# HGRN2 prompt scan moved from 64-step to 128-step blocks with a mid-block reference, and RMS-norm sums moved to float32r split matmuls

A Trainium2 kernel in Tile, reviewed for correctness before it was run.

## The reference

~~~python
import jax, jax.numpy as jnp
from jax import lax
import numpy as np
D_MODEL = 2048
BATCH = 1
SEQ = 256
DEPTH = 1
DEC_BATCH = 8
DEC_SEQ = 1
PAST_LEN = 2048
PAGE_SIZE = 128
D_CONV = D_MODEL // 2
CONV_WIDTH = 3
D_HGRN = D_MODEL // 2
HGRN_KDIM = 128
HGRN_HEADS = D_HGRN // HGRN_KDIM
HGRN_VDIM = D_HGRN // HGRN_HEADS
CHUNK = 64
D_FF = 4 * D_MODEL
EPS = 1e-6
IN_SIZES = (D_CONV, D_CONV, D_CONV, D_HGRN, D_HGRN, D_HGRN, D_HGRN, D_MODEL, D_MODEL)
N_IN = sum(IN_SIZES)
kernel_name = "hybrid_shortconv_hgrn2_gated_merge_step"
def rmsnorm(x, g):
    xf = x.astype(jnp.float32)
    y = xf * lax.rsqrt(jnp.mean(xf * xf, axis=-1, keepdims=True) + EPS)
    return (y * g.astype(jnp.float32)).astype(x.dtype)
def hgrn2_chunked(q, k, v, log_f, s0):
    bn, t, h, _ = q.shape
    dv = v.shape[-1]
    L = min(CHUNK, t)
    pad = (-t) % L
    def prep(a):
        a = jnp.pad(a.astype(jnp.float32), ((0, 0), (0, pad), (0, 0), (0, 0)))
        return a.reshape(bn, -1, L, h, a.shape[-1]).transpose(0, 3, 1, 2, 4)
    qc, kc, vc, lf = prep(q), prep(k), prep(v), prep(log_f)
    b = jnp.cumsum(lf, axis=3)
    q_in = qc * jnp.exp(b)
    k_in = kc * jnp.exp(-b)
    scores = jnp.einsum('bhnld,bhnsd->bhnls', q_in, k_in)
    causal = jnp.tril(jnp.ones((L, L), dtype=bool))
    scores = jnp.where(causal, scores, 0.0)
    o_intra = jnp.einsum('bhnls,bhnse->bhnle', scores, vc)
    b_last = b[:, :, :, -1:, :]
    k_end = kc * jnp.exp(b_last - b)
    delta = jnp.einsum('bhnld,bhnle->nbhde', k_end, vc)
    decay = jnp.exp(b_last[:, :, :, 0, :]).transpose(2, 0, 1, 3)
    def step(S, inp):
        dec, dl = inp
        return dec[..., None] * S + dl, S
    s_fin, s_starts = lax.scan(step, s0.astype(jnp.float32), (decay, delta))
    o_inter = jnp.einsum('bhnld,nbhde->bhnle', q_in, s_starts)
    o = (o_intra + o_inter).transpose(0, 2, 3, 1, 4).reshape(bn, -1, h, dv)[:, :t]
    return o, s_fin
def layer(x, conv_state, hgrn_state, lb, norm_mix, w_in, conv_w, onorm_g,
          w_branch_a, w_branch_b, w_out, norm_ffn, w_up, w_down):
    bn, t, _ = x.shape
    hx = rmsnorm(x, norm_mix)
    proj = hx @ w_in
    cuts = [int(c) for c in np.cumsum(IN_SIZES)[:-1]]
    hc, bg, cg, q, fz, iv, og, ga, gb = jnp.split(proj, cuts, axis=-1)
    u = cg * hc
    buf = jnp.concatenate([conv_state.astype(u.dtype), u], axis=1)
    conv = conv_w[0] * buf[:, :t] + conv_w[1] * buf[:, 1:t + 1] + conv_w[2] * buf[:, 2:t + 2]
    a = bg * conv
    new_conv = buf[:, t:]
    f = lb + (1.0 - lb) * jax.nn.sigmoid(fz.astype(jnp.float32))
    log_f = jnp.log(f)
    kk = 1.0 - f
    shp = (bn, t, HGRN_HEADS, HGRN_KDIM)
    o, s_new = hgrn2_chunked(jax.nn.silu(q).reshape(shp), kk.reshape(shp),
                             iv.reshape(bn, t, HGRN_HEADS, HGRN_VDIM), log_f.reshape(shp),
                             hgrn_state)
    o = rmsnorm(o.astype(x.dtype), onorm_g) * jax.nn.silu(og.reshape(bn, t, HGRN_HEADS, HGRN_VDIM))
    o = o.reshape(bn, t, D_HGRN)
    mix = jax.nn.sigmoid(ga) * (a @ w_branch_a) + jax.nn.sigmoid(gb) * (o @ w_branch_b)
    x = x + mix @ w_out
    h2 = rmsnorm(x, norm_ffn)
    x = x + jnp.square(jax.nn.relu(h2 @ w_up)) @ w_down
    return x, new_conv, s_new.astype(hgrn_state.dtype)
def setup_inputs(seed: int = 0) -> dict:
    key = jax.random.key(seed)
    ks = jax.random.split(key, 16)
    f32 = jnp.float32
    nrm = lambda k, s, sc: jax.random.normal(k, s, f32) * sc
    return {
        "x_prompt": nrm(ks[0], (BATCH, SEQ, D_MODEL), 1.0),
        "x_sample": nrm(ks[1], (DEC_BATCH, DEC_SEQ, D_MODEL), 1.0),
        "state_conv": nrm(ks[2], (DEPTH, DEC_BATCH, CONV_WIDTH - 1, D_CONV), 1.0),
        "state_hgrn": nrm(ks[3], (DEPTH, DEC_BATCH, HGRN_HEADS, HGRN_KDIM, HGRN_VDIM), 1.0),
        "norm_mix": 1.0 + nrm(ks[4], (DEPTH, D_MODEL), 0.02),
        "w_in": nrm(ks[5], (DEPTH, D_MODEL, N_IN), D_MODEL ** -0.5),
        "conv_w": nrm(ks[6], (DEPTH, CONV_WIDTH, D_CONV), CONV_WIDTH ** -0.5),
        "lb_logits": nrm(ks[7], (DEPTH + 1, D_HGRN), 0.1),
        "onorm_g": 1.0 + nrm(ks[8], (DEPTH, HGRN_VDIM), 0.02),
        "w_branch_a": nrm(ks[9], (DEPTH, D_CONV, D_MODEL), D_CONV ** -0.5),
        "w_branch_b": nrm(ks[10], (DEPTH, D_HGRN, D_MODEL), D_HGRN ** -0.5),
        "w_out": nrm(ks[11], (DEPTH, D_MODEL, D_MODEL), D_MODEL ** -0.5),
        "norm_ffn": 1.0 + nrm(ks[12], (DEPTH, D_MODEL), 0.02),
        "w_up": nrm(ks[13], (DEPTH, D_MODEL, D_FF), D_MODEL ** -0.5),
        "w_down": nrm(ks[14], (DEPTH, D_FF, D_MODEL), D_FF ** -0.5),
        "norm_final": 1.0 + nrm(ks[15], (D_MODEL,), 0.02),
    }
def reference(x_prompt, x_sample, state_conv, state_hgrn, norm_mix, w_in, conv_w,
              lb_logits, onorm_g, w_branch_a, w_branch_b, w_out, norm_ffn, w_up,
              w_down, norm_final):
    lb_all = jnp.cumsum(jax.nn.softmax(lb_logits.astype(jnp.float32), axis=0), axis=0)
    yp, ys = x_prompt, x_sample
    conv_p, hgrn_p, conv_s, hgrn_s = [], [], [], []
    for l in range(DEPTH):
        params = (lb_all[l], norm_mix[l], w_in[l], conv_w[l], onorm_g[l], w_branch_a[l],
                  w_branch_b[l], w_out[l], norm_ffn[l], w_up[l], w_down[l])
        zc = jnp.zeros((yp.shape[0], CONV_WIDTH - 1, D_CONV), yp.dtype)
        zh = jnp.zeros((yp.shape[0], HGRN_HEADS, HGRN_KDIM, HGRN_VDIM), yp.dtype)
        yp, c, s = layer(yp, zc, zh, *params)
        conv_p.append(c)
        hgrn_p.append(s)
        ys, c, s = layer(ys, state_conv[l], state_hgrn[l], *params)
        conv_s.append(c)
        hgrn_s.append(s)
    yp = rmsnorm(yp, norm_final)
    ys = rmsnorm(ys, norm_final)
    return (yp, ys, jnp.stack(conv_p), jnp.stack(hgrn_p), jnp.stack(conv_s), jnp.stack(hgrn_s))
_drawn_inputs = setup_inputs
def setup_inputs(seed=0):
    import zlib
    import numpy as np
    out = dict(_drawn_inputs(seed))
    spreads = {}
    factors = {'onorm_g': 8.0, 'norm_ffn': 3.444, 'norm_final': 2.743}
    for name, (base, spread) in spreads.items():
        noise = np.random.default_rng([zlib.crc32(name.encode()), seed]).standard_normal(out[name].shape)
        drawn = base * np.exp(spread * noise) if base else spread * noise
        out[name] = __import__('jax').numpy.asarray(drawn.astype(out[name].dtype))
    for name, factor in factors.items():
        out[name] = (out[name] * factor).astype(out[name].dtype)
    return out
~~~

## The kernel before

This version passed the check below.

~~~python
from contextlib import ExitStack
import concourse.bass as bass
import concourse.tile as tile
from concourse import bass_utils, mybir
from concourse.masks import make_identity
from concourse._compat import with_exitstack
F32 = mybir.dt.float32
F32R = mybir.dt.float32r
U32 = mybir.dt.uint32
AF = mybir.ActivationFunctionType
ALU = mybir.AluOpType
AX = mybir.AxisListType
P = 128
TP = 256
TS = 8
T = TP + TS
NK = 16
NC_ = 8
NH = 8
NFF = 64
NQ = 4
CH = 64
EPS = 1e-6
HC, BG, CG, QQ, FZ, IV, OG, GA, GB = 0, 8, 16, 24, 32, 40, 48, 56, 72
NH2 = NH // 2
PAIR = [[b + 2 * j + i for b in (QQ, FZ, IV, OG) for i in range(2)] for j in range(NH2)]
HEAD = PAIR[0][:4]
REST = [m for m in range(88) if m not in HEAD]
C_NMIX, C_NFFN, C_NFIN, C_CW, C_LB, C_ON = 0, 16, 32, 48, 72, 88
N_PAR = 89
@with_exitstack
def hybrid_step(ctx: ExitStack, tc: tile.TileContext, x, par, sconv, shg, w_hd, w_in, w_br, w_out, w_up, w_dn,
                y, nconv_p, nhg_p, nconv_s, nhg_s):
    nc = tc.nc
    PS = bass.MemoryType.PSUM
    const = ctx.enter_context(tc.tile_pool(name="const", bufs=1))
    wraw = ctx.enter_context(tc.tile_pool(name="wraw", bufs=2))
    wsp = ctx.enter_context(tc.tile_pool(name="wsp", bufs=4))
    act = ctx.enter_context(tc.tile_pool(name="act", bufs=32))
    actx = ExitStack()
    aop = actx.enter_context(tc.tile_pool(name="aop", bufs=32, side="right"))
    tmp = ctx.enter_context(tc.tile_pool(name="tmp", bufs=8))
    acc = ctx.enter_context(tc.tile_pool(name="acc", bufs=5, space=PS))
    mps = ctx.enter_context(tc.tile_pool(name="mps", bufs=3, space=PS))
    dram = ctx.enter_context(tc.tile_pool(name="dram", bufs=1, space=bass.MemoryType.DRAM))
    def part(pool, tag, name, at=320 - T):
        return pool.tile([P, 320], F32R, tag=tag, name=name)[:, at:at + T]
    def split(src, hi, lo):
        nc.scalar.copy(hi, src)
        nc.vector.tensor_tensor(lo, src, hi.bitcast(F32), op=ALU.subtract)
    const.tile([P, 24], F32, name="pad_const")
    raws = [wraw]
    def fetch_w(src):
        pool = raws.pop(0)
        raws.append(pool)
        w = pool.tile([P, 2048], F32, tag="w", name="w")
        nc.sync.dma_start(w, src)
        return w
    def split_w(w, h):
        hi = wsp.tile([P, 8, P], F32R, tag="hi", name="whi")
        lo = wsp.tile([P, 8, P], F32R, tag="lo", name="wlo")
        split(w[:, h * 1024:(h + 1) * 1024].rearrange("p (k c) -> p k c", c=P), hi, lo)
        return [(hi[:, k], lo[:, k]) for k in range(8)]
    def load_w(src):
        w = fetch_w(src)
        return split_w(w, 0) + split_w(w, 1)
    def gemm(ps, wk, xs, ks=None):
        n = len(wk)
        for k in ks or range(n):
            (wh, wl), (xh, xl) = wk[k], xs[k]
            nc.tensor.matmul(ps, wh, xh, start=(k == 0), stop=False)
            nc.tensor.matmul(ps, wh, xl, start=False, stop=False)
            nc.tensor.matmul(ps, wl, xh, start=False, stop=(k == n - 1))
    def acc_tile(name):
        return acc.tile([P, 512], F32, tag="acc", name=name)[:, :T]
    def t264(name):
        return tmp.tile([P, T], F32, tag="t", name=name)
    ones = const.tile([P, P], F32, name="ones")
    nc.vector.memset(ones, 1.0)
    eps = const.tile([P, 1], F32, name="eps")
    nc.vector.memset(eps, EPS)
    warm = const.tile([P, 1], F32, name="warm")
    nc.scalar.activation(warm, eps, AF.Sqrt)
    wps = mps.tile([P, 512], F32, tag="m", name="wps")
    for _ in range(10):
        nc.tensor.matmul(wps[:, :P], ones, ones, start=True, stop=True)
    NB = T // 3
    def sumsq(ps, ss, start, stop):
        for b in range(3):
            nc.tensor.matmul(ps[:NB, b:b + 1], ss[:, b * NB:(b + 1) * NB], ones[:, 0:1],
                             start=(start and b == 0), stop=(stop and b == 2))
    def rstd_diag(ps, n, name):
        r = const.tile([NB, 3], F32, name="r_" + name)
        nc.vector.tensor_scalar(r, ps[:NB, 0:3], 1.0 / n, EPS, op0=ALU.mult, op1=ALU.add)
        nc.vector.reciprocal(r, r)
        nc.scalar.activation(r, r, AF.Sqrt)
        dg = const.tile([NB, 3, NB], F32, tag="dg", name="dg_" + name)
        nc.vector.tensor_tensor(dg, ident[:NB, 0:NB].unsqueeze(1).broadcast_to([NB, 3, NB]),
                                r.unsqueeze(2).broadcast_to([NB, 3, NB]), op=ALU.mult)
        return dg
    def rstd_bcast(dg, name):
        bps = mps.tile([P, 512], F32, tag="m", name="bps_" + name)[:, :T]
        nc.tensor.matmul(bps, ones[:NB], dg.rearrange("p b t -> p (b t)"), start=True, stop=True)
        return bps
    pt = const.tile([P, N_PAR], F32, name="pt")
    xg = []
    ss1 = const.tile([P, T], F32, tag="ss", name="ss1")
    p0 = ExitStack()
    xp = p0.enter_context(tc.tile_pool(name="xp", bufs=1))
    xsq = xp.tile([P, 4, T], F32, name="xsq")
    hps = [acc_tile(f"hd{i}") for i in range(4)]
    xts, wts = [], []
    for g in range(4):
        xts.append(xp.tile([P, 4, T], F32, name=f"xt{g}"))
        wts.append(xp.tile([P, 4, 512], F32, name=f"wt{g}"))
    with tc.high_priority():
        nc.scalar.dma_start(pt, par)
        for j in range(4):
            nc.sync.dma_start(wts[0][:, j:j + 1], w_hd[0][:, j:j + 1])
            nc.scalar.dma_start(xts[0][:, j:j + 1], x[:, j:j + 1, :])
        for g in range(1, 4):
            for j0 in (0, 2):
                nc.sync.dma_start(wts[g][:, j0:j0 + 2], w_hd[g][:, j0:j0 + 2])
                nc.sync.dma_start(xts[g][:, j0:j0 + 2], x[:, 4 * g + j0:4 * g + j0 + 2, :])
    for g in range(4):
        xt, w = xts[g], wts[g]
        whi = [wsp.tile([P, 2, 512], F32R, tag="hi", name="whi") for _ in range(2)]
        wlo = [wsp.tile([P, 2, 512], F32R, tag="lo", name="wlo") for _ in range(2)]
        for j in range(4):
            k = 4 * g + j
            gk = pt[:, C_NMIX + k:C_NMIX + k + 1]
            hi = part(act, "xg", f"xgh{k}")
            lo = part(act, "xg", f"xgl{k}")
            wh, wl = whi[j // 2][:, j % 2], wlo[j // 2][:, j % 2]
            if g == 0:
                (nc.vector.tensor_copy if k == 0 else nc.scalar.copy)(wh, w[:, j])
                nc.scalar.activation(hi, xt[:, j], AF.Copy, scale=gk)
                nc.vector.tensor_tensor(wl, w[:, j], wh.bitcast(F32), op=ALU.subtract)
            else:
                if j % 2 == 0:
                    split(w[:, j:j + 2], whi[j // 2], wlo[j // 2])
                nc.scalar.activation(hi, xt[:, j], AF.Copy, scale=gk)
            nc.vector.scalar_tensor_tensor(lo, xt[:, j], gk, hi.bitcast(F32), op0=ALU.mult, op1=ALU.subtract)
            xg.append((hi, lo))
            for a, b, st, sp in ((wh, hi, k == 0, False), (wl, hi, False, False), (wh, lo, False, k == NK - 1)):
                for i in range(4):
                    nc.tensor.matmul(hps[i], a[:, i * P:(i + 1) * P], b, start=st, stop=sp)
        if g == 0:
            nc.scalar.activation(xsq, xt, AF.Square)
        else:
            sq = xp.tile([P, 4, T], F32, tag="xsq2", name="sq", bufs=2)
            nc.scalar.activation(sq, xt, AF.Square)
            nc.vector.tensor_tensor(xsq, xsq, sq, op=ALU.add)
    nc.vector.tensor_tensor(xsq[:, 0:2], xsq[:, 0:2], xsq[:, 2:4], op=ALU.add)
    nc.vector.tensor_tensor(ss1, xsq[:, 0], xsq[:, 1], op=ALU.add)
    p0.close()
    ident = const.tile([P, P], F32, name="ident")
    make_identity(nc, ident)
    cmask = const.tile([P, 2, P], F32, name="cmask")
    nc.gpsimd.memset(cmask, 1.0)
    nc.gpsimd.affine_select(out=cmask, in_=cmask, compare_op=ALU.is_ge, fill=0.0, base=0,
                            pattern=[[0, 2], [1, P]], channel_multiplier=-1)
    nc.gpsimd.memset(cmask[0:CH, :, CH:P], 0.0)
    smask = const.tile([P, TP], F32, name="smask")
    nc.gpsimd.memset(smask, 1.0)
    nc.gpsimd.memset(smask.rearrange("p (n l) -> p n l", l=CH)[:, :, 0:1], 0.0)
    rstd1 = const.tile([P, T], F32, tag="rstd", name="rstd1")
    ao = {}
    hctx = ExitStack()
    hp = hctx.enter_context(tc.tile_pool(name="hp", bufs=1))
    def pair_tile(name, tag=None, bufs=1, w=T):
        return hp.tile([P, 2, w], F32, tag=tag or name, name=name, bufs=bufs)
    def kend_home(name):
        return hp.tile([P, 12 * CH], F32, tag="kend", name=name)
    scm = [hp.tile([P, 2, P], F32, name=f"scm{i}") for i in range(2)]
    for t in scm:
        nc.gpsimd.memset(t, 0.0)
    sc = hp.tile([P, NC_, TS, 2], F32, name="sc")
    nc.gpsimd.dma_start(out=sc, in_=sconv)
    ncp = hp.tile([P, NC_, 2], F32, name="ncp")
    ncs = hp.tile([P, NC_, TS, 2], F32, name="ncs")
    ub = [hp.tile([P, 2 + TP], F32, name=f"ub{i}") for i in range(2)]
    us = [hp.tile([P, TS, 3], F32, name=f"us{i}") for i in range(2)]
    for u in ub:
        nc.gpsimd.memset(u[:, 0:2], 0.0)
    def hgrn(j, q, fz, iv, og):
        st = {}
        def s0():
            st["kk"] = pair_tile("kk", w=TP)
            sig = kend_home("sig")[:, :2 * T].rearrange("p (a t) -> p a t", a=2)
            nc.scalar.activation(sig, q, AF.Sigmoid)
            nc.scalar.activation(fz, fz, AF.Sigmoid)
            nc.vector.tensor_tensor(q, q, sig, op=ALU.mult)
            for i in range(2):
                h = 2 * j + i
                nc.vector.tensor_scalar(fz[:, i], fz[:, i], oml[:, h:h + 1], lb[:, h:h + 1],
                                        op0=ALU.mult, op1=ALU.add)
            nc.gpsimd.tensor_scalar(st["kk"], fz[:, :, :TP], -1.0, 1.0, op0=ALU.mult, op1=ALU.add)
            st["gs"] = hp.tile([P, 2, 2, TS], F32, tag="gs", name="gs")
            nc.gpsimd.tensor_copy(out=st["gs"][:, 0], in_=fz[:, :, TP:])
            nc.gpsimd.tensor_copy(out=st["gs"][:, 1], in_=q[:, :, TP:])
        def s1():
            sig = kend_home("sig")[:, :2 * T].rearrange("p (a t) -> p a t", a=2)
            nc.scalar.activation(sig, og, AF.Sigmoid)
            nc.vector.tensor_tensor(og, og, sig, op=ALU.mult)
            st["lf"] = pair_tile("lf", tag="eb", w=TP)
            nc.scalar.activation(st["lf"], fz[:, :, :TP], AF.Ln)
        def s1p():
            st["gsps"] = mps.tile([P, 512], F32, tag="m", name="gsps")
            nc.tensor.transpose(out=st["gsps"][:32, :P], in_=st["gs"].rearrange("p a b c -> p (a b c)"),
                                identity=ident)
        def s2():
            gsT = hp.tile([32, P], F32, tag="gsT", name="gsT")
            nc.scalar.copy(gsT, st["gsps"][:32, :P])
            scr = st["scr"] = dram.tile([2, 2, TS, P], F32, name=f"scr{j}")
            nc.sync.dma_start(scr.rearrange("a b c d -> (a b c) d"), gsT)
            fl = lambda a: a.rearrange("p a t -> p (a t)")
            b = fl(pair_tile("b"))[:, :2 * TP]
            for i in range(2):
                nc.vector.tensor_tensor_scan(b[:, i * TP:(i + 1) * TP], smask, st["lf"][:, i], initial=0.0,
                                             op0=ALU.mult, op1=ALU.add)
            st["kend"] = kend_home("kend").rearrange("p (n c l) -> p n c l", c=3, l=CH)
            kend = st["kend"][:, :, 0:3:2]
            b4 = b.rearrange("p (n c l) -> p n c l", c=2, l=CH)
            nc.vector.tensor_tensor(kend, b4[:, :, :, CH - 1:CH].broadcast_to([P, 4, 2, CH]), b4, op=ALU.subtract)
            st["b"] = b.rearrange("p (a t) -> p a t", a=2)
        def s_upd(i, ts):
            fb, qb, so = st["s", i]
            for t in ts:
                v = iv[:, i, TP + t:TP + t + 1]
                nc.vector.scalar_tensor_tensor(so[:, t], so[:, t], v, fb[:, t], op0=ALU.subtract, op1=ALU.mult)
                nc.scalar.activation(so[:, t], so[:, t], AF.Identity, bias=v)
        def s_out(i):
            fb, qb, so = st["s", i]
            nc.vector.tensor_tensor(qb, qb, so, op=ALU.mult)
            nc.sync.dma_start(nhg_s[2 * j + i], so)
        def s_red(i):
            nc.vector.tensor_reduce(out=st["o"][:, i, TP:], in_=st["s", i][1], axis=AX.X, op=ALU.add)
        def s3():
            for i in range(2):
                fb = hp.tile([P, TS, P], F32, tag="fb", name="fb", bufs=2)
                qb = hp.tile([P, TS, P], F32, tag="qb", name="qb", bufs=2)
                so = hp.tile([P, TS, P], F32, tag="so", name="so", bufs=2)
                nc.sync.dma_start(so, shg[2 * j + i])
                nc.sync.dma_start(fb, st["scr"][0, i].partition_broadcast(P))
                nc.sync.dma_start(qb, st["scr"][1, i].partition_broadcast(P))
                st["s", i] = fb, qb, so
            st["eb"], st["kin"] = pair_tile("eb", w=TP), pair_tile("kin")[:, :, :TP]
            kend = st["kend"][:, :, 0:3:2]
            nc.scalar.activation(kend, kend, AF.Exp)
            nc.scalar.activation(st["kin"], st["b"], AF.Exp, scale=-1.0)
            nc.scalar.activation(st["eb"], st["b"], AF.Exp)
        def s4():
            qin = st["qin"] = hp.tile([P, 2, 5, CH], F32, tag="qin", name="qin")
            kend, kin = st["kend"], st["kin"]
            eb4 = st["eb"].rearrange("p a (n l) -> p a n l", l=CH)
            blocks = lambda a: a.rearrange("p a (m c l) -> p (a m) c l", c=2, l=CH)
            nc.vector.tensor_tensor(kend[:, :, 0:3:2], kend[:, :, 0:3:2], blocks(st["kk"]), op=ALU.mult)
            nc.vector.tensor_tensor(kend[:, :, 1], kend[:, :, 0],
                                    blocks(st["eb"])[:, :, 1, CH - 1:CH].broadcast_to([P, 4, CH]), op=ALU.mult)
            nc.vector.tensor_tensor(kin, kin, st["kk"], op=ALU.mult)
            nc.vector.tensor_tensor(qin[:, :, 0:4].rearrange("p a n l -> p a (n l)"), q[:, :, :TP], st["eb"],
                                    op=ALU.mult)
            nc.vector.tensor_tensor(qin[:, :, 4], qin[:, :, 3],
                                    eb4[:, :, 2, CH - 1:CH].broadcast_to([P, 2, CH]), op=ALU.mult)
            d = st["d"] = hp.tile([P, 2, 1], F32, tag="d", name="d")
            nc.vector.tensor_tensor(d, eb4[:, :, 2, CH - 1:CH], eb4[:, :, 3, CH - 1:CH], op=ALU.mult)
        def s4p():
            for i in range(2):
                ps = mps.tile([P, 512], F32, tag="m", name="trps")
                p3 = ps.rearrange("p (a c) -> p a c", c=P)
                for blk in range(2):
                    r = slice(blk * P, (blk + 1) * P)
                    nc.tensor.transpose(out=p3[:, blk], in_=iv[:, i, r], identity=ident)
                    nc.tensor.transpose(out=p3[:, 2 + blk], identity=ident,
                                        in_=st["kend"][:, 2 * i + blk, 1:3].rearrange("p c l -> p (c l)"))
                st["trps", i] = p3
        def s5():
            for i in range(2):
                st["vk", i] = hp.tile([P, 4, P], F32, tag=f"vk{i}", name=f"vk{i}")
                nc.scalar.copy(st["vk", i], st["trps", i])
            s_upd(0, range(4))
        def sco(i):
            ps = mps.tile([P, 512], F32, tag="m", name="scps")
            p3 = st["scps", i] = ps[:, :3 * P].rearrange("p (a c) -> p a c", c=P)
            qin, kend = st["qin"], st["kend"]
            for blk in range(2):
                r = slice(blk * P, (blk + 1) * P)
                qb = qin[:, i, 2 * blk:2 * blk + 2].rearrange("p c l -> p (c l)")
                nc.tensor.matmul(p3[:, blk], st["kin"][:, i, r], qb, start=(blk == 0), stop=(blk == 1))
            for blk in range(2):
                nc.tensor.matmul(p3[:CH, 2, blk * CH:(blk + 1) * CH], kend[:, 2 * i + blk, 0],
                                 qin[:, i, 2 * blk + 1], start=(blk == 0), stop=(blk == 1))
            vk = st["vk", i]
            ps = mps.tile([P, 512], F32, tag="m", name="dlps")
            dl = st["dl", i] = ps[:, :2 * P].rearrange("p (a c) -> p a c", c=P)
            for blk in range(2):
                nc.tensor.matmul(dl[:, blk], vk[:, 2 + blk, :], vk[:, blk, :], start=(blk == 0), stop=(blk == 1))
        def sta(i):
            dl, sp = st["dl", i], st["scps", i]
            nc.vector.copy_predicated(scm[i], cmask.bitcast(U32), sp[:, 0:2])
            nc.scalar.copy(scm[i][:CH, :, CH:P], sp[:CH, 2].rearrange("p (b l) -> p b l", l=CH))
            S = st["S", i] = st["SS"][:, i]
            nc.vector.tensor_copy(S[:, 0], dl[:, 0])
            nc.vector.scalar_tensor_tensor(S[:, 1], S[:, 0], st["d"][:, i], dl[:, 1], op0=ALU.mult, op1=ALU.add)
        def s6():
            SS = pair_tile("S", tag="b").rearrange("p a t -> p (a t)")[:, :4 * P]
            st["SS"] = SS.rearrange("p (a n c) -> p a n c", a=2, n=2)
            sta(0)
            s_upd(0, range(4, 8))
        def s7():
            sta(1)
            s_upd(1, range(4))
        def s7p():
            for i in range(2):
                ps = st["ops", i] = mps.tile([P, 512], F32, tag="m", name="ops")
                for blk in range(2):
                    r = slice(blk * P, (blk + 1) * P)
                    nc.tensor.matmul(ps[:, r], st["vk", i][:, blk, :], scm[i][:, blk, :],
                                     start=(blk == 0), stop=False)
                nc.tensor.matmul(ps[:, P:2 * P].rearrange("p (c l) -> p c l", l=CH), st["S", i][:, 0],
                                 st["qin"][:, i, 2:5:2], start=False, stop=True)
        def s8():
            o = st["o"] = pair_tile("o", tag="kin")
            for i in range(2):
                nc.scalar.copy(o[:, i, :TP], st["ops", i][:, :TP])
            s_out(0)
            for i in range(2):
                nc.sync.dma_start(nhg_p[2 * j + i], st["S", i][:, 1])
        def s9():
            s_red(0)
            s_upd(1, range(4, 8))
            s_out(1)
        def s10():
            s_red(1)
            st["sq"] = kend_home("sq")[:, :2 * T].rearrange("p (a t) -> p a t", a=2)
            nc.scalar.activation(st["sq"], st["o"], AF.Square)
        def s10p():
            for i in range(2):
                ps = st["onps", i] = mps.tile([P, 512], F32, tag="m", name="onps")[:, :T]
                nc.tensor.matmul(ps, ones, st["sq"][:, i], start=True, stop=True)
        def s11():
            st["rs"] = pair_tile("rs", tag="b")
            for i in range(2):
                nc.scalar.activation(st["rs"][:, i], st["onps", i], AF.Ln, bias=eps, scale=1.0 / P)
        def s12():
            nc.scalar.activation(st["rs"], st["rs"], AF.Exp, scale=-0.5)
            nc.vector.tensor_tensor(og, og, st["o"], op=ALU.mult)
        def s13():
            nc.vector.scalar_tensor_tensor(og, og, pt[:, C_ON:C_ON + 1], st["rs"], op0=ALU.mult, op1=ALU.mult)
        def s14():
            for i in range(2):
                hi = part(aop, "ao", "oh", 0)
                lo = part(aop, "ao", "ol", 0)
                split(og[:, i], hi, lo)
                ao["o", 2 * j + i] = (hi, lo)
        return {0: (s0, None), 1: (s1, s1p), 2: (s2, None), 3: (s3, None), 4: (s4, s4p),
                5: (s5, lambda: sco(0)), 6: (s6, lambda: sco(1)), 7: (s7, s7p), 8: (s8, None),
                9: (s9, None), 10: (s10, s10p), 11: (s11, None), 12: (s12, None), 13: (s13, None), 14: (s14, None)}
    def conv_u(c, hc, cg):
        u, s = ub[c % 2], us[c % 2]
        nc.gpsimd.tensor_tensor(u[:, 2:], cg[:, :TP], hc[:, :TP], op=ALU.mult)
        nc.gpsimd.tensor_tensor(s[:, :, 2], cg[:, TP:], hc[:, TP:], op=ALU.mult)
        nc.gpsimd.tensor_copy(out=s[:, :, 0:2], in_=sc[:, c])
        nc.gpsimd.tensor_copy(out=ncp[:, c], in_=u[:, TP:])
        nc.gpsimd.tensor_copy(out=ncs[:, c], in_=s[:, :, 1:3])
    def conv(c, bg):
        u, s = ub[c % 2], us[c % 2]
        cw = [pt[:, C_CW + 3 * c + r:C_CW + 3 * c + r + 1] for r in range(3)]
        a = t264("conv_a")
        for dst, src in ((a[:, :TP], [u[:, r:r + TP] for r in range(3)]),
                         (a[:, TP:], [s[:, :, r] for r in range(3)])):
            nc.scalar.activation(dst, src[0], AF.Copy, scale=cw[0])
            for r in (1, 2):
                nc.vector.scalar_tensor_tensor(dst, src[r], cw[r], dst, op0=ALU.mult, op1=ALU.add)
        nc.vector.tensor_tensor(a, a, bg, op=ALU.mult)
        return a
    def conv_split(c, a):
        hi = part(aop, "ao", "ah", 0)
        lo = part(aop, "ao", "al", 0)
        split(a, hi, lo)
        ao["a", c] = (hi, lo)
    cv = [(n, b + c, c) for c in range(NC_) for n, b in (("hc", HC), ("bg", BG), ("cg", CG))]
    seq = []
    for j in range(NH2):
        seq += [("pair", m, j) for m in PAIR[j] if m not in HEAD] + (cv[4 * j:4 * j + 4] if j < 3 else cv[12:])
    seq += [("gate", b + m, m) for m in range(2) for b in (GA, GB)]
    todo, todo_pe = {}, {}
    pairs, convs, gate0 = {}, {}, []
    raw, wk = {}, {}
    late = [("pair", m, 0, hps[n]) for n, m in enumerate(HEAD)]
    def at(slot, f, pe=None):
        todo.setdefault(slot, []).append(f)
        if pe:
            todo_pe.setdefault(slot, []).append(pe)
    def evac(slot, kind, m, c, ps):
        if kind == "pair":
            if c not in pairs:
                pairs[c] = [pair_tile(n, bufs=2) for n in ("q", "fz", "iv", "og")]
            n = PAIR[c].index(m)
            out = pairs[c][n // 2][:, n % 2]
        else:
            out = t264(kind)
        nc.vector.tensor_tensor(out, ps, rstd1, op=ALU.mult)
        if kind == "pair":
            if m == PAIR[c][-1]:
                for d, (f, pe) in hgrn(c, *pairs[c]).items():
                    at(slot + d, f, pe)
        elif kind == "gate":
            gate0.append(out)
        else:
            convs[kind, c] = out
            if kind == "cg":
                at(slot, lambda: conv_u(c, convs["hc", c], convs["cg", c]))
                at(slot + 1, lambda: convs.update({c: conv(c, convs["bg", c])}))
                at(slot + 2, lambda: conv_split(c, convs[c]))
    def fetch(i):
        if i < len(seq):
            raw[i] = fetch_w(w_in[REST.index(seq[i][1])])
    def half(i, h):
        if i < len(seq):
            wk.setdefault(i, []).extend(split_w(raw[i], h))
    with tc.manual_schedule():
        for i in range(2):
            fetch(i)
        half(0, 0)
        half(0, 1)
        ps1 = mps.tile([P, 512], F32, tag="m", name="ps1")
        sumsq(ps1, ss1, True, True)
        dg1 = rstd_diag(ps1, 2048, "rstd1")
        for i in range(len(seq) + 1):
            fetch(i + 2)
            if i > 0:
                while late:
                    evac(i, *late.pop(0))
            half(i + 1, 0)
            half(i + 1, 1)
            for f in todo.pop(i, ()):
                f()
            if i == len(seq):
                break
            ps = acc_tile("proj")
            if i == 0:
                gemm(ps, wk[i], xg, range(8))
                nc.scalar.copy(rstd1, rstd_bcast(dg1, "rstd1"))
                gemm(ps, wk[i], xg, range(8, 16))
                lbx = const.tile([P, 2, NC_], F32, name="lbx")
                lbm = const.tile([P, NC_], F32, name="lbm")
                lb = const.tile([P, NC_], F32, name="lb")
                oml = const.tile([P, NC_], F32, name="oml")
                lg = pt[:, C_LB:C_LB + 16].rearrange("p (r c) -> p r c", r=2)
                nc.vector.tensor_tensor(lbm, lg[:, 0], lg[:, 1], op=ALU.max)
                for r in range(2):
                    nc.vector.tensor_tensor(lbx[:, r], lg[:, r], lbm, op=ALU.subtract)
                nc.scalar.activation(lbx, lbx, AF.Exp)
                nc.vector.tensor_tensor(lbm, lbx[:, 0], lbx[:, 1], op=ALU.add)
                nc.vector.reciprocal(lbm, lbm)
                nc.vector.tensor_tensor(lb, lbx[:, 0], lbm, op=ALU.mult)
                nc.vector.tensor_scalar(oml, lb, -1.0, 1.0, op0=ALU.mult, op1=ALU.add)
            else:
                gemm(ps, wk.pop(i), xg)
            late.append((*seq[i], ps))
            for f in todo_pe.pop(i, ()):
                f()
        assert not todo and not todo_pe
    nc.gpsimd.dma_start(out=nconv_p, in_=ncp)
    nc.gpsimd.dma_start(out=nconv_s, in_=ncs)
    hctx.close()
    def proj(m, out):
        ps = acc_tile(f"proj{m}")
        gemm(ps, load_w(w_in[REST.index(m)]), xg)
        nc.vector.tensor_tensor(out, ps, rstd1, op=ALU.mult)
    mx = ctx.enter_context(tc.tile_pool(name="mx", bufs=32))
    raws.append(ctx.enter_context(tc.tile_pool(name="wraw2", bufs=2)))
    mix = []
    for m in range(NK):
        sg = []
        for base in (GA, GB):
            if m < 2:
                t = gate0.pop(0)
            else:
                t = t264("gate")
                proj(base + m, t)
            nc.scalar.activation(t, t, AF.Sigmoid)
            sg.append(t)
        wk = load_w(w_br[m])
        for i, n in enumerate(("a", "o")):
            ps = acc_tile(f"br{m}{n}")
            gemm(ps, wk[8 * i:8 * i + 8], [ao[n, c] for c in range(8)])
            nc.vector.tensor_tensor(sg[i], sg[i], ps, op=ALU.mult)
        nc.vector.tensor_tensor(sg[0], sg[0], sg[1], op=ALU.add)
        hi = part(mx, "mx", "mxh")
        lo = part(mx, "mx", "mxl")
        split(sg[0], hi, lo)
        mix.append((hi, lo))
    actx.close()
    x2p = ctx.enter_context(tc.tile_pool(name="x2p", bufs=1))
    x2t = [x2p.tile([P, 4, T], F32, name=f"x2t{g}") for g in range(4)]
    x2, x2g = [], []
    ss2 = const.tile([P, T], F32, tag="ss", name="ss2")
    for m in range(NK):
        xr = t264("xr")
        nc.sync.dma_start(xr, x[:, m, :])
        wk = load_w(w_out[m])
        ps = acc_tile(f"wo{m}")
        gemm(ps, wk, mix)
        t = x2t[m // 4][:, m % 4]
        nc.vector.tensor_tensor(t, ps, xr, op=ALU.add)
        gk = pt[:, C_NFFN + m:C_NFFN + m + 1]
        hi = part(act, "xg", "x2h")
        lo = part(act, "xg", "x2l")
        nc.scalar.activation(hi, t, AF.Copy, scale=gk)
        nc.vector.scalar_tensor_tensor(lo, t, gk, hi.bitcast(F32), op0=ALU.mult, op1=ALU.subtract)
        if m == 0:
            nc.gpsimd.tensor_tensor(ss2, t, t, op=ALU.mult)
        else:
            sq = t264("sq2")
            nc.scalar.activation(sq, t, AF.Square)
            nc.gpsimd.tensor_tensor(ss2, ss2, sq, op=ALU.add)
        x2.append(t)
        x2g.append((hi, lo))
    ss3 = const.tile([P, T], F32, tag="ss", name="ss3")
    rstd2 = None
    for qd in range(NQ):
        hh = []
        for m in range(NK):
            wk = load_w(w_up[qd * NK + m])
            ps = acc_tile("up")
            gemm(ps, wk, x2g)
            if rstd2 is None:
                ps2 = mps.tile([P, 512], F32, tag="m", name="ps2")
                sumsq(ps2, ss2, True, True)
                rstd2 = const.tile([P, T], F32, tag="rstd", name="rstd2")
                nc.scalar.copy(rstd2, rstd_bcast(rstd_diag(ps2, 2048, "rstd2"), "rstd2"))
            t = t264("h")
            nc.vector.scalar_tensor_tensor(t, ps, 0.0, rstd2, op0=ALU.max, op1=ALU.mult)
            nc.scalar.activation(t, t, AF.Square)
            hi = part(mx, "mx", "hh")
            lo = part(mx, "mx", "hl")
            split(t, hi, lo)
            hh.append((hi, lo))
        for m in range(NK):
            wk = load_w(w_dn[qd, m])
            ps = acc_tile("dn")
            gemm(ps, wk, hh)
            nc.vector.tensor_tensor(x2[m], x2[m], ps, op=ALU.add)
            if qd < NQ - 1:
                continue
            if m == 0:
                nc.scalar.activation(ss3, x2[m], AF.Square)
            else:
                sq = t264("sq3")
                nc.scalar.activation(sq, x2[m], AF.Square)
                if m < NK - 1:
                    nc.vector.tensor_tensor(ss3, ss3, sq, op=ALU.add)
            if m < NK - 1:
                nc.scalar.activation(x2[m], x2[m], AF.Copy, scale=pt[:, C_NFIN + m:C_NFIN + m + 1])
            else:
                sumsq(ps3, sq, False, True)
            if m == NK - 2:
                ps3 = mps.tile([P, 512], F32, tag="m", name="ps_rstd3")
                sumsq(ps3, ss3, True, False)
    with tc.manual_schedule():
        bps = rstd_bcast(rstd_diag(ps3, 2048, "rstd3"), "rstd3")
        bp = bps.unsqueeze(1)
        for m, n in ((0, 2), (2, 2), (4, 4), (8, 4), (12, 3)):
            t = x2t[m // 4][:, m % 4:m % 4 + n]
            nc.vector.tensor_tensor(t, t, bp.broadcast_to([P, n, T]), op=ALU.mult)
            nc.sync.dma_start(y[:, m:m + n, :], t)
        nc.vector.scalar_tensor_tensor(x2[-1], x2[-1], pt[:, C_NFIN + 15:C_NFIN + 16], bps,
                                       op0=ALU.mult, op1=ALU.mult)
        nc.sync.dma_start(y[:, 15:16, :], x2t[3][:, 3:4])
_OUTS = [(P, NK, T), (P, NC_, 2), (NH, P, P), (P, NC_, TS, 2), (NH, P, TS, P)]
def kernel(**inputs):
    import numpy as _np
    import concourse.bacc as _bacc
    import concourse.tile as _tile
    from concourse import mybir as _mybir
    from concourse.bass_utils import run_bass_kernel_spmd as _run
    i = {k: _np.asarray(v) for k, v in inputs.items()}
    cols = lambda v: v.reshape(-1, P).T
    tiled = lambda w: w.reshape(w.shape[0] // P, P, w.shape[1] // P, P).transpose(2, 1, 0, 3)
    xa = _np.concatenate([i["x_prompt"][0], i["x_sample"][:, 0]], axis=0)
    wi = tiled(i["w_in"][0])
    wa, wb = tiled(i["w_branch_a"][0]), tiled(i["w_branch_b"][0])
    wd = i["w_down"][0].reshape(NQ, NK, P, NK, P).transpose(0, 3, 2, 1, 4)
    lay = {
        "x": xa.reshape(T, NK, P).transpose(2, 1, 0),
        "par": _np.concatenate([
            cols(i["norm_mix"][0]), cols(i["norm_ffn"][0]), cols(i["norm_final"]),
            i["conv_w"][0].reshape(3, NC_, P).transpose(2, 1, 0).reshape(P, -1),
            i["lb_logits"].reshape(2, NC_, P).transpose(2, 0, 1).reshape(P, -1),
            cols(i["onorm_g"][0])], axis=1),
        "sconv": i["state_conv"][0].reshape(TS, 2, NC_, P).transpose(3, 2, 0, 1),
        "shg": i["state_hgrn"][0].transpose(1, 3, 0, 2),
        "w_hd": wi[HEAD].reshape(4, P, 4, 4, P).transpose(2, 1, 3, 0, 4).reshape(4, P, 4, 512),
        "w_in": wi[REST].reshape(84, P, 2048),
        "w_br": _np.concatenate([wa, wb], axis=2).reshape(NK, P, 2048),
        "w_out": tiled(i["w_out"][0]).reshape(NK, P, 2048),
        "w_up": tiled(i["w_up"][0]).reshape(NFF, P, 2048),
        "w_dn": wd.reshape(NQ, NK, P, 2048),
    }
    nc = _bacc.Bacc("TRN2", target_bir_lowering=False, num_devices=1)
    arrays, args = {}, []
    for name, a in lay.items():
        a = _np.ascontiguousarray(a)
        arrays[f"in_{name}_dram"] = a
        args.append(nc.dram_tensor(f"in_{name}_dram", a.shape, _mybir.dt.from_np(a.dtype), kind="ExternalInput").ap())
    for n, shape in enumerate(_OUTS):
        args.append(nc.dram_tensor(f"out_{n}_dram", shape, _mybir.dt.float32, kind="ExternalOutput").ap())
    with _tile.TileContext(nc, schedule_with_timeline_sim=True) as tc:
        hybrid_step(tc, *args)
    r = _run(nc, [arrays], core_ids=[0])
    got = [_np.asarray(r.results[0][f"out_{n}_dram"]) for n in range(len(_OUTS))]
    ya = got[0].transpose(2, 1, 0).reshape(T, NK * P)
    c = _np.ascontiguousarray
    return (c(ya[None, :TP]), c(ya[TP:, None]),
            c(got[1].transpose(2, 1, 0).reshape(1, 1, 2, NC_ * P)),
            c(got[2][None, None]),
            c(got[3].transpose(2, 3, 1, 0).reshape(1, TS, 2, NC_ * P)),
            c(got[4].transpose(2, 0, 3, 1)[None]))
~~~

## The change

The prompt part of the HGRN2 mixer now works in two blocks of 128 steps, the width of the PE array, in place of four chunks of 64. The exponents are taken relative to step 63 of each block so that they stay small, which removes the cross-chunk score matmuls, the extra decay products and the five-slot query buffer. Sums of squares for the first two norms and for the head norm go through a hi/lo float32r split and a matmul with all ones, which also broadcasts the sum to every partition. One head accumulator moves from the `acc` PSUM pool to `mps`.

~~~diff
--- before.py
+++ after.py
@@ -47,9 +47,9 @@
         return pool.tile([P, 320], F32R, tag=tag, name=name)[:, at:at + T]
     def split(src, hi, lo):
         nc.scalar.copy(hi, src)
         nc.vector.tensor_tensor(lo, src, hi.bitcast(F32), op=ALU.subtract)
-    const.tile([P, 24], F32, name="pad_const")
+    const.tile([P, 40], F32, name="pad_const")
     raws = [wraw]
     def fetch_w(src):
         pool = raws.pop(0)
         raws.append(pool)
@@ -76,8 +76,10 @@
     def t264(name):
         return tmp.tile([P, T], F32, tag="t", name=name)
     ones = const.tile([P, P], F32, name="ones")
     nc.vector.memset(ones, 1.0)
+    ones_r = const.tile([P, P], F32R, name="ones_r")
+    nc.gpsimd.tensor_copy(out=ones_r, in_=ones)
     eps = const.tile([P, 1], F32, name="eps")
     nc.vector.memset(eps, EPS)
     warm = const.tile([P, 1], F32, name="warm")
     nc.scalar.activation(warm, eps, AF.Sqrt)
@@ -97,8 +99,19 @@
         dg = const.tile([NB, 3, NB], F32, tag="dg", name="dg_" + name)
         nc.vector.tensor_tensor(dg, ident[:NB, 0:NB].unsqueeze(1).broadcast_to([NB, 3, NB]),
                                 r.unsqueeze(2).broadcast_to([NB, 3, NB]), op=ALU.mult)
         return dg
+    def rstd_all(ss, n, name):
+        parts = [tmp.tile([P, T], F32R, tag="t", name=f"{name}_{p}") for p in ("hi", "lo")]
+        split(ss, *parts)
+        ps = mps.tile([P, 512], F32, tag="m", name="ps_" + name)[:, :T]
+        for p in range(2):
+            nc.tensor.matmul(ps, ones_r, parts[p], start=(p == 0), stop=(p == 1))
+        r = const.tile([P, T], F32, tag="rstd", name=name)
+        nc.vector.tensor_scalar(r, ps, 1.0 / n, EPS, op0=ALU.mult, op1=ALU.add)
+        nc.vector.reciprocal(r, r)
+        nc.scalar.activation(r, r, AF.Sqrt)
+        return r
     def rstd_bcast(dg, name):
         bps = mps.tile([P, 512], F32, tag="m", name="bps_" + name)[:, :T]
         nc.tensor.matmul(bps, ones[:NB], dg.rearrange("p b t -> p (b t)"), start=True, stop=True)
         return bps
@@ -107,9 +120,9 @@
     ss1 = const.tile([P, T], F32, tag="ss", name="ss1")
     p0 = ExitStack()
     xp = p0.enter_context(tc.tile_pool(name="xp", bufs=1))
     xsq = xp.tile([P, 4, T], F32, name="xsq")
-    hps = [acc_tile(f"hd{i}") for i in range(4)]
+    hps = [acc_tile(f"hd{i}") for i in range(3)] + [mps.tile([P, 512], F32, tag="m", name="hd3")[:, :T]]
     xts, wts = [], []
     for g in range(4):
         xts.append(xp.tile([P, 4, T], F32, name=f"xt{g}"))
         wts.append(xp.tile([P, 4, 512], F32, name=f"wt{g}"))
@@ -159,20 +172,18 @@
     cmask = const.tile([P, 2, P], F32, name="cmask")
     nc.gpsimd.memset(cmask, 1.0)
     nc.gpsimd.affine_select(out=cmask, in_=cmask, compare_op=ALU.is_ge, fill=0.0, base=0,
                             pattern=[[0, 2], [1, P]], channel_multiplier=-1)
-    nc.gpsimd.memset(cmask[0:CH, :, CH:P], 0.0)
     smask = const.tile([P, TP], F32, name="smask")
     nc.gpsimd.memset(smask, 1.0)
-    nc.gpsimd.memset(smask.rearrange("p (n l) -> p n l", l=CH)[:, :, 0:1], 0.0)
-    rstd1 = const.tile([P, T], F32, tag="rstd", name="rstd1")
+    nc.gpsimd.memset(smask.rearrange("p (n l) -> p n l", l=P)[:, :, 0:1], 0.0)
     ao = {}
     hctx = ExitStack()
     hp = hctx.enter_context(tc.tile_pool(name="hp", bufs=1))
     def pair_tile(name, tag=None, bufs=1, w=T):
         return hp.tile([P, 2, w], F32, tag=tag or name, name=name, bufs=bufs)
-    def kend_home(name):
-        return hp.tile([P, 12 * CH], F32, tag="kend", name=name)
+    def wide_home(name, tag, dt=F32):
+        return hp.tile([P, 2 * T], dt, tag=tag, name=name)
     scm = [hp.tile([P, 2, P], F32, name=f"scm{i}") for i in range(2)]
     for t in scm:
         nc.gpsimd.memset(t, 0.0)
     sc = hp.tile([P, NC_, TS, 2], F32, name="sc")
@@ -186,9 +197,9 @@
     def hgrn(j, q, fz, iv, og):
         st = {}
         def s0():
             st["kk"] = pair_tile("kk", w=TP)
-            sig = kend_home("sig")[:, :2 * T].rearrange("p (a t) -> p a t", a=2)
+            sig = wide_home("sig", "kend").rearrange("p (a t) -> p a t", a=2)
             nc.scalar.activation(sig, q, AF.Sigmoid)
             nc.scalar.activation(fz, fz, AF.Sigmoid)
             nc.vector.tensor_tensor(q, q, sig, op=ALU.mult)
             for i in range(2):
@@ -199,12 +210,12 @@
             st["gs"] = hp.tile([P, 2, 2, TS], F32, tag="gs", name="gs")
             nc.gpsimd.tensor_copy(out=st["gs"][:, 0], in_=fz[:, :, TP:])
             nc.gpsimd.tensor_copy(out=st["gs"][:, 1], in_=q[:, :, TP:])
         def s1():
-            sig = kend_home("sig")[:, :2 * T].rearrange("p (a t) -> p a t", a=2)
+            sig = wide_home("sig", "kend").rearrange("p (a t) -> p a t", a=2)
             nc.scalar.activation(sig, og, AF.Sigmoid)
             nc.vector.tensor_tensor(og, og, sig, op=ALU.mult)
-            st["lf"] = pair_tile("lf", tag="eb", w=TP)
+            st["lf"] = wide_home("lf", "eb")[:, :2 * TP].rearrange("p (a t) -> p a t", a=2)
             nc.scalar.activation(st["lf"], fz[:, :, :TP], AF.Ln)
         def s1p():
             st["gsps"] = mps.tile([P, 512], F32, tag="m", name="gsps")
             nc.tensor.transpose(out=st["gsps"][:32, :P], in_=st["gs"].rearrange("p a b c -> p (a b c)"),
@@ -218,12 +229,13 @@
             b = fl(pair_tile("b"))[:, :2 * TP]
             for i in range(2):
                 nc.vector.tensor_tensor_scan(b[:, i * TP:(i + 1) * TP], smask, st["lf"][:, i], initial=0.0,
                                              op0=ALU.mult, op1=ALU.add)
-            st["kend"] = kend_home("kend").rearrange("p (n c l) -> p n c l", c=3, l=CH)
-            kend = st["kend"][:, :, 0:3:2]
-            b4 = b.rearrange("p (n c l) -> p n c l", c=2, l=CH)
-            nc.vector.tensor_tensor(kend, b4[:, :, :, CH - 1:CH].broadcast_to([P, 4, 2, CH]), b4, op=ALU.subtract)
+            b3 = b.rearrange("p (n l) -> p n l", l=P)
+            st["kin"], st["kend"] = (wide_home(n, tag)[:, :2 * TP].rearrange("p (n l) -> p n l", l=P)
+                                     for n, tag in (("kin", "kin"), ("kend", "kend")))
+            for dst, at in ((st["kend"], P - 1), (st["kin"], CH - 1)):
+                nc.vector.tensor_tensor(dst, b3[:, :, at:at + 1].broadcast_to([P, 4, P]), b3, op=ALU.subtract)
             st["b"] = b.rearrange("p (a t) -> p a t", a=2)
         def s_upd(i, ts):
             fb, qb, so = st["s", i]
             for t in ts:
@@ -244,66 +256,53 @@
                 nc.sync.dma_start(so, shg[2 * j + i])
                 nc.sync.dma_start(fb, st["scr"][0, i].partition_broadcast(P))
                 nc.sync.dma_start(qb, st["scr"][1, i].partition_broadcast(P))
                 st["s", i] = fb, qb, so
-            st["eb"], st["kin"] = pair_tile("eb", w=TP), pair_tile("kin")[:, :, :TP]
-            kend = st["kend"][:, :, 0:3:2]
-            nc.scalar.activation(kend, kend, AF.Exp)
-            nc.scalar.activation(st["kin"], st["b"], AF.Exp, scale=-1.0)
-            nc.scalar.activation(st["eb"], st["b"], AF.Exp)
+            st["qmid"] = wide_home("qmid", "qmid")[:, :2 * TP].rearrange("p (n l) -> p n l", l=P)
+            st["eb"] = wide_home("eb", "eb")[:, :TP].rearrange("p (a l) -> p a l", a=2)
+            nc.scalar.activation(st["kend"], st["kend"], AF.Exp)
+            nc.scalar.activation(st["qmid"], st["kin"], AF.Exp, scale=-1.0)
+            nc.scalar.activation(st["kin"], st["kin"], AF.Exp)
+            nc.scalar.activation(st["eb"], st["b"][:, :, P:], AF.Exp)
         def s4():
-            qin = st["qin"] = hp.tile([P, 2, 5, CH], F32, tag="qin", name="qin")
-            kend, kin = st["kend"], st["kin"]
-            eb4 = st["eb"].rearrange("p a (n l) -> p a n l", l=CH)
-            blocks = lambda a: a.rearrange("p a (m c l) -> p (a m) c l", c=2, l=CH)
-            nc.vector.tensor_tensor(kend[:, :, 0:3:2], kend[:, :, 0:3:2], blocks(st["kk"]), op=ALU.mult)
-            nc.vector.tensor_tensor(kend[:, :, 1], kend[:, :, 0],
-                                    blocks(st["eb"])[:, :, 1, CH - 1:CH].broadcast_to([P, 4, CH]), op=ALU.mult)
-            nc.vector.tensor_tensor(kin, kin, st["kk"], op=ALU.mult)
-            nc.vector.tensor_tensor(qin[:, :, 0:4].rearrange("p a n l -> p a (n l)"), q[:, :, :TP], st["eb"],
-                                    op=ALU.mult)
-            nc.vector.tensor_tensor(qin[:, :, 4], qin[:, :, 3],
-                                    eb4[:, :, 2, CH - 1:CH].broadcast_to([P, 2, CH]), op=ALU.mult)
-            d = st["d"] = hp.tile([P, 2, 1], F32, tag="d", name="d")
-            nc.vector.tensor_tensor(d, eb4[:, :, 2, CH - 1:CH], eb4[:, :, 3, CH - 1:CH], op=ALU.mult)
+            kk = st["kk"].rearrange("p a (n l) -> p (a n) l", l=P)
+            qin = st["qin"] = hp.tile([P, 2, P], F32, tag="qin", name="qin")
+            nc.vector.tensor_tensor(st["kend"], st["kend"], kk, op=ALU.mult)
+            nc.vector.tensor_tensor(st["kin"], st["kin"], kk, op=ALU.mult)
+            qmid = st["qmid"].rearrange("p (a n) l -> p a (n l)", a=2)
+            nc.vector.tensor_tensor(qmid, q[:, :, :TP], qmid, op=ALU.mult)
+            nc.vector.tensor_tensor(qin, q[:, :, P:TP], st["eb"], op=ALU.mult)
         def s4p():
             for i in range(2):
                 ps = mps.tile([P, 512], F32, tag="m", name="trps")
                 p3 = ps.rearrange("p (a c) -> p a c", c=P)
                 for blk in range(2):
                     r = slice(blk * P, (blk + 1) * P)
                     nc.tensor.transpose(out=p3[:, blk], in_=iv[:, i, r], identity=ident)
-                    nc.tensor.transpose(out=p3[:, 2 + blk], identity=ident,
-                                        in_=st["kend"][:, 2 * i + blk, 1:3].rearrange("p c l -> p (c l)"))
+                    nc.tensor.transpose(out=p3[:, 2 + blk], in_=st["kend"][:, 2 * i + blk], identity=ident)
                 st["trps", i] = p3
         def s5():
             for i in range(2):
                 st["vk", i] = hp.tile([P, 4, P], F32, tag=f"vk{i}", name=f"vk{i}")
                 nc.scalar.copy(st["vk", i], st["trps", i])
             s_upd(0, range(4))
         def sco(i):
             ps = mps.tile([P, 512], F32, tag="m", name="scps")
-            p3 = st["scps", i] = ps[:, :3 * P].rearrange("p (a c) -> p a c", c=P)
-            qin, kend = st["qin"], st["kend"]
+            p3 = st["scps", i] = ps[:, :2 * P].rearrange("p (a c) -> p a c", c=P)
             for blk in range(2):
-                r = slice(blk * P, (blk + 1) * P)
-                qb = qin[:, i, 2 * blk:2 * blk + 2].rearrange("p c l -> p (c l)")
-                nc.tensor.matmul(p3[:, blk], st["kin"][:, i, r], qb, start=(blk == 0), stop=(blk == 1))
-            for blk in range(2):
-                nc.tensor.matmul(p3[:CH, 2, blk * CH:(blk + 1) * CH], kend[:, 2 * i + blk, 0],
-                                 qin[:, i, 2 * blk + 1], start=(blk == 0), stop=(blk == 1))
+                nc.tensor.matmul(p3[:, blk], st["kin"][:, 2 * i + blk], st["qmid"][:, 2 * i + blk],
+                                 start=(blk == 0), stop=(blk == 1))
             vk = st["vk", i]
             ps = mps.tile([P, 512], F32, tag="m", name="dlps")
             dl = st["dl", i] = ps[:, :2 * P].rearrange("p (a c) -> p a c", c=P)
             for blk in range(2):
                 nc.tensor.matmul(dl[:, blk], vk[:, 2 + blk, :], vk[:, blk, :], start=(blk == 0), stop=(blk == 1))
         def sta(i):
             dl, sp = st["dl", i], st["scps", i]
-            nc.vector.copy_predicated(scm[i], cmask.bitcast(U32), sp[:, 0:2])
-            nc.scalar.copy(scm[i][:CH, :, CH:P], sp[:CH, 2].rearrange("p (b l) -> p b l", l=CH))
+            nc.vector.copy_predicated(scm[i], cmask.bitcast(U32), sp)
             S = st["S", i] = st["SS"][:, i]
             nc.vector.tensor_copy(S[:, 0], dl[:, 0])
-            nc.vector.scalar_tensor_tensor(S[:, 1], S[:, 0], st["d"][:, i], dl[:, 1], op0=ALU.mult, op1=ALU.add)
+            nc.vector.scalar_tensor_tensor(S[:, 1], S[:, 0], st["eb"][:, i, P - 1:P], dl[:, 1], op0=ALU.mult, op1=ALU.add)
         def s6():
             SS = pair_tile("S", tag="b").rearrange("p a t -> p (a t)")[:, :4 * P]
             st["SS"] = SS.rearrange("p (a n c) -> p a n c", a=2, n=2)
             sta(0)
@@ -317,29 +316,35 @@
                 for blk in range(2):
                     r = slice(blk * P, (blk + 1) * P)
                     nc.tensor.matmul(ps[:, r], st["vk", i][:, blk, :], scm[i][:, blk, :],
                                      start=(blk == 0), stop=False)
-                nc.tensor.matmul(ps[:, P:2 * P].rearrange("p (c l) -> p c l", l=CH), st["S", i][:, 0],
-                                 st["qin"][:, i, 2:5:2], start=False, stop=True)
+                nc.tensor.matmul(ps[:, P:2 * P], st["S", i][:, 0], st["qin"][:, i], start=False, stop=True)
         def s8():
-            o = st["o"] = pair_tile("o", tag="kin")
+            o = st["o"] = wide_home("o", "kin").rearrange("p (a t) -> p a t", a=2)
             for i in range(2):
                 nc.scalar.copy(o[:, i, :TP], st["ops", i][:, :TP])
             s_out(0)
             for i in range(2):
                 nc.sync.dma_start(nhg_p[2 * j + i], st["S", i][:, 1])
+        def squares(i):
+            if i == 0:
+                st["sq"], st["sqh"], st["sql"] = (wide_home(n, tag, dt).rearrange("p (a t) -> p a t", a=2) for n, tag, dt
+                                                  in (("sq", "kend", F32), ("sqh", "qmid", F32R), ("sql", "eb", F32R)))
+            nc.scalar.activation(st["sq"][:, i], st["o"][:, i], AF.Square)
+            split(st["sq"][:, i], st["sqh"][:, i], st["sql"][:, i])
         def s9():
             s_red(0)
+            squares(0)
             s_upd(1, range(4, 8))
             s_out(1)
         def s10():
             s_red(1)
-            st["sq"] = kend_home("sq")[:, :2 * T].rearrange("p (a t) -> p a t", a=2)
-            nc.scalar.activation(st["sq"], st["o"], AF.Square)
+            squares(1)
         def s10p():
             for i in range(2):
                 ps = st["onps", i] = mps.tile([P, 512], F32, tag="m", name="onps")[:, :T]
-                nc.tensor.matmul(ps, ones, st["sq"][:, i], start=True, stop=True)
+                nc.tensor.matmul(ps, ones_r, st["sqh"][:, i], start=True, stop=False)
+                nc.tensor.matmul(ps, ones_r, st["sql"][:, i], start=False, stop=True)
         def s11():
             st["rs"] = pair_tile("rs", tag="b")
             for i in range(2):
                 nc.scalar.activation(st["rs"][:, i], st["onps", i], AF.Ln, bias=eps, scale=1.0 / P)
@@ -424,11 +429,9 @@
         for i in range(2):
             fetch(i)
         half(0, 0)
         half(0, 1)
-        ps1 = mps.tile([P, 512], F32, tag="m", name="ps1")
-        sumsq(ps1, ss1, True, True)
-        dg1 = rstd_diag(ps1, 2048, "rstd1")
+        rstd1 = None
         for i in range(len(seq) + 1):
             fetch(i + 2)
             if i > 0:
                 while late:
@@ -441,9 +444,9 @@
                 break
             ps = acc_tile("proj")
             if i == 0:
                 gemm(ps, wk[i], xg, range(8))
-                nc.scalar.copy(rstd1, rstd_bcast(dg1, "rstd1"))
+                rstd1 = rstd_all(ss1, 2048, "rstd1")
                 gemm(ps, wk[i], xg, range(8, 16))
                 lbx = const.tile([P, 2, NC_], F32, name="lbx")
                 lbm = const.tile([P, NC_], F32, name="lbm")
                 lb = const.tile([P, NC_], F32, name="lb")
@@ -527,12 +530,9 @@
             wk = load_w(w_up[qd * NK + m])
             ps = acc_tile("up")
             gemm(ps, wk, x2g)
             if rstd2 is None:
-                ps2 = mps.tile([P, 512], F32, tag="m", name="ps2")
-                sumsq(ps2, ss2, True, True)
-                rstd2 = const.tile([P, T], F32, tag="rstd", name="rstd2")
-                nc.scalar.copy(rstd2, rstd_bcast(rstd_diag(ps2, 2048, "rstd2"), "rstd2"))
+                rstd2 = rstd_all(ss2, 2048, "rstd2")
             t = t264("h")
             nc.vector.scalar_tensor_tensor(t, ps, 0.0, rstd2, op0=ALU.max, op1=ALU.mult)
             nc.scalar.activation(t, t, AF.Square)
             hi = part(mx, "mx", "hh")
~~~

## The check

The check is the build for the chip, then a run in the instruction-level simulator with its race detector on. The run must end, and the outputs must be finite and agree with the reference within bounds. The ways it can end:

A. it passes
B. a data race: two accesses to the same memory (SBUF, PSUM or DRAM) that nothing orders, a PSUM bank conflict among them
C. a semaphore race: a wait that different increments can meet, or an increment or clear that is not ordered with a wait and can change what the wait sees
D. deadlock or hang: instructions wait on each other for ever, whether the build finds the cycle, the simulator stops, or the run times out
E. NaN or inf turns up in an output or on the way
F. wrong values: finite, but they differ from the reference by more than the check allows
G. a read of memory that was never written or still holds another tile's data, or an access out of bounds
H. the build refuses the kernel: no space, an operand or instruction that the hardware rules do not allow, or a check of the builder such as low-precision accumulation
I. the chip stops the program with an error

## The review, before the run

**Block algebra.** `smask` is now zero at columns 0 and 128, so the scan restarts per 128-step block. `kend` holds b_127−b and `kin` holds b_63−b.
- `qmid` is written as exp(−kin) before `kin` is exponentiated in place, and both run on ACT in that order.
- Scores are q·kk·exp(b_l−b_s). `cmask` keeps l ≥ s over the full 128×128, now that the memset of its `[0:CH, :, CH:P]` corner is gone. The masked part of `scm` stays at its initial zero.
- The final state uses `st["eb"][:, i, P - 1:P]`, which is exp of block 1's whole decay. The inter-block term multiplies `S[:, 0]` by q·eb over columns 128..255. Both match the recurrence.

**Overflow.** log f averages about −0.3, since lb is near 0.5. Over 64 steps that is about −19, with extremes near −25. A discarded upper-triangle score is then at most about e^50 to e^60, far below the fp32 limit. Causal products are at most 1 per channel.

**Shapes.** `b3`, `kin`, `kend` and `qmid` are [P,4,128] with index 2·i+blk. `kk` merges cleanly as (a n). `eb` and `qin` are [P,2,128]. All consumers agree.

**Shared slots in `hp` (one buffer per tag).**
- `kend`: sig, sig, kend (last read by the transposes of `s4p`), sq (`s9`).
- `eb`: lf (read in `s2`), eb (last read in `s7`), sql (`s9`, read in `s10p`).
- `qmid`: qmid (last read in `s6`'s PE part), sqh (`s9`).
- `kin`: kin, now first written in `s2`, then o (`s8`, last read in `s12`).
- `b`: b (last read in `s3`), S (`s6`, read by `s7p` and the output DMA), rs (`s11`).

Pairs start 12 slots apart, so stages 12–14 of one pair meet stages 0–2 of the next, older pair first. The next pair's `lf`, `b` and `kin` come after the last readers of `sql`, `rs` and `o`. No slot wait points forward in the manual order.

**Split squares.** `squares(0)` follows `s_red(0)` and the copies of `s8`, so all 264 columns of o are written. `squares(1)` follows `s_red(1)`. `s10p` reads both halves afterwards.

**PSUM.** 5 + 3 banks are unchanged. `wps`, `hd3` and `ps_rstd1` fill the three `mps` slots. `hd3` is evacuated at i=1, long before `gsps` at slot 5. `acc` now has more slack. In `sco`, `start=(blk == 0)` clears the bank once and block 1 then overwrites clear bits. The `ops` group keeps the same scheme.

**`rstd_all`.** At i=0 the ACT copy and DVE subtract come before anything that waits on the second half of the gemm, so there is no cycle. The two `tmp` tiles fit in 8 slots. `rstd1` is bound before the first `evac` at i=1. For `rstd2`, the parts precede the `h` tiles in tag order. The hi/lo split keeps over 20 bits and ones are exact.

**SBUF.** This is tight. Assuming 32-byte padding, `const` is 7552, `wraw` 16384, `wsp` 32768, `act` and `aop` 40960 each, `tmp` 8448 and `hp` about 65280. The total is 212352 bytes. The Trainium skill's SBUF page gives 224 KiB less a 16 KiB reserve, which is 212992. The old version needs 212192 by the same count, so growth is only 160 bytes and about 640 remain.

**Least trusted.** `nc.gpsimd.tensor_copy(out=ones_r, in_=ones)` is the first float32r write from GpSimd; earlier ones come from ACT and DVE. Tags `t`, `eb` and `qmid` also now mix F32 and F32R. Both dtypes are 4 bytes, slots are sized by the largest tile, and each float32r operand is produced by an instruction with a float32r output. Together with the SBUF margin, this leaves a refused build as the main residual risk.

Chances: A 87%, B 1%, C 1%, D 2%, E 1%, F 2%, G 1%, H 5%, I 0%.

Forecast: A

## The result

The version passed the check. It also gave the right result on a Trainium2 chip.

## Which parts matter

Each of these was run through the same check:

- the change without its part at lines 275 to 305 (from `nc.tensor.transpose(out=p3[:, 2 + blk], identity=ident,`) of the kernel before: was refused by the build ("ValueError: Input dims and shape must have the same length. input_dims = [["p"], ["c"], ["l"]], input_shape = [128, 2] /   line 619, in kernel: hybrid_step(tc, *args) /   line 474, in hybrid_step: f()")

## Why

**The layouts changed together.** `kend` is now built as four blocks of 128 by `.rearrange("p (n l) -> p n l", l=P)`, and `s4p` transposes `st["kend"][:, 2 * i + blk]`. The run that left out the part from that transpose to the state update was refused with `input_shape = [128, 2]`. On the new layout, the old slice `[:, 2 * i + blk, 1:3]` takes two columns and has no third dimension for `"p c l -> p (c l)"`. `s4p` is queued one slot before `sco(0)`, whose old `qin` slice would also be [128, 2], so by code order the transpose fails first. That run shows that the consumers must move with the producers. It says nothing about values, because it never ran.

**The block algebra.** `smask` is zeroed every `P` columns, so each scan segment is one 128-step block. `kin` holds b_63 − b_s, and the order in `s3` matters:

- `nc.scalar.activation(st["qmid"], st["kin"], AF.Exp, scale=-1.0)`
- `nc.scalar.activation(st["kin"], st["kin"], AF.Exp)`

Swapping the two would feed the already exponentiated tile into `qmid` and give wrong values (not run). Keeping the deleted `cmask[0:CH, :, CH:P]` memset would drop every score from the first half of a block to the second (not run). The state update needs the decay of the whole second block, which is `st["eb"][:, i, P - 1:P]`, since `eb` is the exponential of `st["b"][:, :, P:]`.

**Shared single-buffer tags.** Pairs start at slots 4, 16, 28 and 40.

- `kin` now takes its slot in `s2`. The previous pair's `o` in that slot is last read in `s12`, two slots earlier.
- `eb` passes from `lf` (read in `s2`) to `eb` (read in `s7`) to `sql` (written from `s9`, read in `s10p`). The next `lf` comes three slots after that.
- `qmid` is last read by `sco(1)` at slot 6 of the pair, and `sqh` starts in `s9`.
- `b` is last read by the `eb` exponential in `s3`. `S` follows in `s6` and `rs` in `s11`, and the next scan comes one slot after `s13`.

For these tags every release comes before the wait in code order, so none of them adds a cycle to the manual schedule. Tile supplies the semaphores.

**PSUM.** The inter-block matmul `nc.tensor.matmul(ps[:, P:2 * P], st["S", i][:, 0], st["qin"][:, i], start=False, stop=True)` must add to the second block's intra term. Only block 0 has `start`. The Trainium skill's PSUM page states that such a matmul clears the written-bits of the whole bank. Block 1 therefore overwrites and sets its bits, and the last matmul adds. By the written-bit rule, giving block 1 its own `start` would still leave the right values on a chip, because nothing adds to block 0 afterwards (not run).

**Norm sums.** The column sum over `ones_r` delivers the total to all 128 partitions at once, so `rstd_all` needs no diagonal and no broadcast. `rstd1` is bound in trip 0, and the first `evac` runs in trip 1.

**Space.** By the tile sizes, `const` grows by 512 bytes per partition and `hp` shrinks by 352. The net growth is 160 bytes, and the build accepted it.

**Not settled.** No run isolates the float32r norm sums, the mid-block reference, the move of `hd3` to `mps` or the larger `pad_const`. By the averages in the review, a reference at the start of the block would also have stayed inside fp32 range for these inputs (not run). How near the outputs come to the check's bounds is not shown.

## On a chip

This version also gave the right result on a Trainium2 chip, so little stays open for these inputs. In general a simulator pass does not show what written-bits an earlier kernel left in PSUM, which persist across kernels by the Trainium skill's PSUM page. By the code, each accumulation here opens with a `start` matmul in its bank.

## The review in hindsight

The forecast was right. Among the steps that carried it were the walk through the shared tags with last readers named for most tenants ("`kin`: kin, now first written in `s2`, then o (`s8`, last read in `s12`)"), the spacing of 12 slots, and the byte count that put the growth at 160 with room left.

The review put its residual doubt on a refused build, naming the GpSimd write of `ones_r` and the SBUF margin; the build accepted both.

Two steps were thinner than they look. The overflow paragraph uses an average of log f, about −0.3, and estimated extremes, and not the bound f ≥ lb. By that bound a discarded score could be far larger than e^60. For the outputs the code has a further guard: `copy_predicated` with `cmask` copies only kept entries, and each score is a separate sum over the key dimension. That guard would not keep an inf from turning up on the way, which the check also counts under E. "The hi/lo split keeps over 20 bits" was stated without support from any line or page.

## What to carry to other kernels

When a producer's tile layout changes, follow every slice and rearrange of it to the last consumer; here, leaving one group of consumers on the old layout was refused by the build. When tags with one buffer are given new tenants in a manual schedule, list the last reader of each tenant and the slot of the next first write, across neighbouring trips as well as within one. In a PSUM bank that holds several column blocks, check which matmuls clear the bank, that each block's first matmul clears its bits or finds them clear, and that no clear falls between a partial sum and a later addition to it.
